# A change to a kernel

A Trainium2 kernel in raw Bass. Each change is traced through the code before it is run; then its result is given, and at the end why.

## The inputs

From the reference program:

~~~python
D_MODEL = 1024
BATCH = 1
SEQ = 256
DEPTH = 2
CHUNK = 64
N_A_LAYERS = DEPTH // 2
N_B_LAYERS = DEPTH - N_A_LAYERS
EPS = 1e-6
MA_HEADS = 8
MA_QK = 64
MA_V = D_MODEL // MA_HEADS
MA_CONV = 4
MA_QK_COLS = 2 * MA_HEADS * MA_QK
MA_PROJ = MA_QK_COLS + 2 * D_MODEL + 2 * MA_HEADS
SB_HEADS = 16
SB_DIM = D_MODEL // SB_HEADS
SB_BLOCK = 128
PEER_HEADS = 8
PEER_NKEYS = 128
PEER_EXPERTS = PEER_NKEYS * PEER_NKEYS
PEER_QDIM = 256
PEER_TOPK = 16
PEER_BLOCK = 128
N_EVEN = (DEPTH + 1) // 2
N_ODD = DEPTH // 2
DIFF_HEADS = 4
DIFF_QK_DIM = 64
DIFF_V_DIM = 2 * DIFF_QK_DIM
ATTN_Q_BLOCK = 128
MOBA_HEADS = 4
MOBA_HEAD_DIM = 128
MOBA_BLOCK = 256
MOBA_TOPK = 3
MOBA_Q_CHUNK = 64
DIFF_QK_W = DIFF_HEADS * 2 * DIFF_QK_DIM
DIFF_V_W = DIFF_HEADS * DIFF_V_DIM
MOBA_W = MOBA_HEADS * MOBA_HEAD_DIM
HY_IN_W = 2 * DIFF_QK_W + DIFF_V_W + 3 * MOBA_W
HY_MIX_W = DIFF_V_W + MOBA_W
GLA_HEADS = 4
GLA_K_W = D_MODEL // 2
GLA_V_W = D_MODEL
GLA_DK = GLA_K_W // GLA_HEADS
LN_EPS = 1e-5
def setup_inputs(seed=0):
    out = dict(first_inputs(seed))
    for name, value in second_inputs(seed + 1).items():
        if name != "x":
            out[name + "_2"] = value
    return out
def setup_inputs(seed=0):
    import zlib
    import numpy as np
    out = dict(_drawn_inputs(seed))
    spreads = {}
    factors = {'ada_b': 3.009,
     'norm_mix_g': 5.918,
     'norm_ffn_g': 4.028,
     'ma_hnorm_g': 7.322,
     'kv_ada_b': 8.0,
     'kv_norm_g': 7.892,
     'k_norm_g': 8.0,
     'sb_q_norm_g': 8.0,
     'diff_lambda_2': 2.998,
     'diff_subln_2': 30.19,
     'gla_b_gate_2': 8.0,
     'gla_norm_2': 26.594}
    for name, (base, spread) in spreads.items():
        noise = np.random.default_rng([zlib.crc32(name.encode()), seed]).standard_normal(out[name].shape)
        drawn = base * np.exp(spread * noise) if base else spread * noise
        out[name] = jnp.asarray(drawn.astype(out[name].dtype))
    for name, factor in factors.items():
        out[name] = (out[name] * factor).astype(out[name].dtype)
    return out
~~~

## The kernel

This version passes the check below. Parts that the changes do not touch are left out, as marked.

~~~python
import numpy as np
import concourse.bass as bass
from concourse import mybir
from concourse.alu_op_type import AluOpType as ALU
from contextlib import ExitStack
D = 1024
T = 256
TB = T // 128
RING = 4
SPLITS = 3
EPS = 1e-6
LN_EPS = 1e-5
ALPHA = 4.0 ** 0.25
# ... lines 14 to 20 stand in the diff
SPLIT_BEFORE, SPLIT_AT, SPLIT_TILES = {}, {}, []
N_TILES = 0
for _name, _n in TILES:
    FIRST[_name] = N_TILES
# ... lines 25 to 32 left out
def build(nc, io, out):
# ... lines 34 to 40 left out
    with ctx:
        def sem(name):
            return ctx.enter_context(nc.semaphore(name))
# ... lines 44 to 47 left out
        ident = sbuf("ident", [128, 128])
        iota = sbuf("iota", [128, 128])
        stat = sbuf("stat", [128, 256])
# ... lines 51 to 61 left out
        rows = arena[:, 8 * T:8 * T + 3 * D].rearrange("p (r n) -> p r n", r=3)
        tok = arena[:, 8 * T + 3 * D:8 * T + 5 * D].rearrange("p (a n) -> p a n", a=TB)
        COMMON = 8 * T + 5 * D
        SHIFT, SCALE, GAIN = range(3)
# ... lines 66 to 81 left out
        class Chain:
            def __init__(self, eng, name):
                self.eng, self.sem, self.n = eng, sem(name), 0
            def __call__(self, *instructions):
# ... lines 86 to 88 left out
                self.eng.wait_ge(self.sem, self.n)
        after_dve = Chain(dve, "dve_step_done")
# ... lines 91 to 93 left out
        consts_in = sem("consts_in")
        x_in = sem("x_in")
        c_in = sem("c_in")
        bias_in = sem("bias_in")
        silu_c_ready = sem("silu_c_ready")
        mod_row_ready = sem("mod_row_ready")
# ... lines 100 to 106 stand in the diff
        src_ready = sem("src_ready")
        turned = sem("turned")
# ... lines 109 to 115 stand in the diff
        hidden_high = sem("hidden_high_ready")
        hidden_ready = sem("hidden_ready")
        gate_w_high = sem("gate_weight_high")
        gate_w_ready = sem("gate_weight_split")
        out_done = sem("out_done")
# ... lines 121 to 136 left out
        def rests_pool(t0, n):
            for t in range(t0, t0 + n):
                pool.wait_ge(high_ready, SPLIT_AT[t] + 1)
                w = split_w(t)
                pool.tensor_tensor(w[:, REST, :], ring[:, t % RING, :], w[:, HIGH, :].bitcast(fp32), ALU.subtract).then_inc(split_ready, 1)
# ... lines 142 to 151 left out
        def lin_cols(t, dst):
            pe.wait_ge(split_ready, SPLIT_AT[t] + 1)
            w = split_w(t)
            for c in range(8):
                mm = passes(dst, lambda part: w[:, part, c * 128:(c + 1) * 128], lambda part: hTsplit[:, part, c, :], c == 0, c == 7)
# ... lines 157 to 161 left out
        def gate_w_dve(n, src):
            dve.wait_ge(gate_w_high, n + 1)
            dve.tensor_tensor(gate_w(REST), src, gate_w(HIGH).bitcast(fp32), ALU.subtract).then_inc(gate_w_ready, 1)
        X_TURNS = {9: 4, 13: 5, 14: 6, 16: 7}
# ... lines 166 to 176 stand in the diff
                for q in range(4):
                    c = 4 * cg + q
                    mm = pe.transpose(ps[:, 4 + g, q * 128:(q + 1) * 128], src[:, tb, c * 128:(c + 1) * 128], ident[:])
                mm.then_inc(turned, 1)
        def turn_act(n, dst=hTsplit[:, HIGH]):
            for g in range(4):
                tb, cg = divmod(g, 2)
                act.wait_ge(turned, 4 * n + g + 1)
                act.activation(dst[:, 4 * cg:4 * cg + 4, tb * 128:(tb + 1) * 128],
                               ps[:, 4 + g, :].rearrange("p (q t) -> p q t", q=4), ACT.Copy).then_inc(turned_out, 1)
        def turn_rest_dve(n):
            for g in range(4):
                tb, cg = divmod(g, 2)
                part = lambda k: hTsplit[:, k, 4 * cg:4 * cg + 4, tb * 128:(tb + 1) * 128]
                dve.wait_ge(turned_out, 4 * n + g + 1)
                dve.tensor_tensor(part(REST), ps[:, 4 + g, :].rearrange("p (q t) -> p q t", q=4), part(HIGH).bitcast(fp32),
                                  ALU.subtract).then_inc(x_split_ready, 1)
# ... lines 194 to 197 left out
        ss = stat[:, 0:2]
        var = stat[:, 2:4]
        std = stat[:, 4:6]
        rstd = stat[:, 6:8]
        def std_act(k, n, src, dst):
# ... lines 203 to 222 stand in the diff
                dve.tensor_tensor(dst[:, tb], dst[:, tb], shift, ALU.add).then_inc(src_ready, 1)
        def gated_residual_dve(k, gate, tmp, done_tiles):
            dve.wait_ge(tiles_used, done_tiles)
            dve.wait_ge(gate_in, 16 * (k + 1))
# ... lines 227 to 256 stand in the diff
            pe.wait_ge(tile_full[t % RING], i * (16 * 16 // RING) + 16 * (t // RING + 1))
            for half in range(2):
# ... lines 259 to 261 left out
        def ada_row_pe(t0, bank, i=0):
            for c in range(8):
                ada_tile(t0 + c, c, bank, i)
        def ada_row_act(row, t0, bank, i=0):
            act.wait_ge(tiles_used, i * 16 + (t0 + 8))
            if row:
# ... lines 268 to 282 stand in the diff
                ada_row_pe(FIRST["ada_d"] + 8 * b, 2 * (b % 2), i)
            with pe.Fori(0, 2) as i:
# ... lines 285 to 287 left out
        def ada_d_act():
            with act.Fori(0, 2) as i:
                for b in range(2):
                    ada_row_act(6 + b, FIRST["ada_d"] + 8 * b, 2 * b, i)
            ada_row_act(10, FIRST["ada_d"] + 32, 0)
        def ada_pool(first_row, n_rows):
            with pool.Fori(0, n_rows) as i:
                pool.wait_ge(mod_row_ready, i + (first_row + 1))
                pool.dma_start(mods[bass.ds(i + first_row, 1), :], mod_row, accum_op=ALU.add).then_inc(mod_stored, 16)
        def load_rows(k):
            layer, second = divmod(k, 2)
            base = SHIFT_ROW[k]
            if k:
                pool.wait_ge(x_ready, k)
            for r in range(2):
                pool.wait_ge(mod_stored, 16 * (base + r + 1))
                pool.dma_start(rows[:, r, :], mods[base + r, :].partition_broadcast(128)).then_inc(rows_in, 16)
            gain = io["norm_ffn_g" if second else "norm_mix_g"]
            pool.dma_start(rows[:, GAIN, :], gain[layer, :].partition_broadcast(128)).then_inc(rows_in, 16)
        def load_gate(k, dst):
            row = GATE_ROW[k]
            pool.wait_ge(mod_stored, 16 * (row + 1))
            pool.dma_start(dst, mods[row, :].partition_broadcast(128)).then_inc(gate_in, 16)
# ... lines 311 to 313 left out
        def dense_pe(t0, n, before, jbefore):
# ... lines 315 to 332 left out
            def turn(i, first):
# ... lines 334 to 414 left out
        ml = Place()
# ... lines 416 to 434 left out
        def mlstm_pool():
# ... lines 436 to 438 left out
            for dst, src in ((ml_wg, io["ml_wg"]), (ml_bif, io["ml_bif"]), (ml_conv_w, io["ml_conv_w"]), (ml_mask, io["ml_mask"]),
                             (ml_sel, io["ml_sel"]), (ml_hnorm, io["ml_hnorm"].partition_broadcast(128))):
                pool.dma_start(dst, src).then_inc(ml_par, 16)
        def mlstm_pe():
# ... lines 443 to 469 left out
            def scores(h):
                c, p0 = h // 2, 64 * (h % 2)
                q, k = ml_qkT[p0:p0 + 64, c, :], ml_qkT[p0:p0 + 64, 4 + c, :]
                if h >= 2:
                    pe.wait_ge(ml_p_r, h - 1)
                pe.matmul(ps[:, 4 + h % 2, 0:T], k[:, 0:128], q, start=True, stop=True)
                pe.matmul(ps[:, 4 + h % 2, T:384], k[:, 128:T], q[:, 128:T], start=True, stop=True)
                pe.matmul(ps[:, 6 + h % 2, 0:T], ml_sel[:, h, :], ml_M, start=True, stop=True)
                pe.matmul(ps[:, 6 + h % 2, T:384], ml_sel[:, h, :], ml_M[:, 128:T], start=True, stop=True).then_inc(ml_sc, 1)
# ... lines 479 to 486 left out
            scores(0)
            for h in range(8):
                if h < 7:
                    scores(h + 1)
# ... lines 491 to 494 left out
            pe.wait_ge(mod_row_ready, 5)
# ... lines 496 to 501 stand in the diff
            highs_act(ML_T, 3)
            act.wait_ge(ml_fabs, 1)
            act.activation(ml_lnf, ml_lnf, ACT.Exp, scale=-1.0).then_inc(ml_exp, 1)
# ... lines 505 to 507 left out
            act.activation(ml_nm, ml_sum, ACT.Exp, scale=-1.0).then_inc(ml_nm_ready, 1)
# ... lines 509 to 532 left out
            def heads_out(h):
                act.wait_ge(ml_rd_r, h + 1)
                for tb in range(TB):
                    act.activation(ml_hh[:, tb, h, :], ps[:, 2 + h % 2, 129 * tb:129 * tb + 128], ACT.Copy,
                                   scale=ml_rd[:, h, tb:tb + 1]).then_inc(ml_hh_r, 1)
# ... lines 538 to 543 left out
            highs_act(FIRST["mlstm_out"], 3)
            std_act(1, 16, ml_stat[:, 1], ml_stat[:, 2])
# ... lines 546 to 554 stand in the diff
            dve.wait_ge(ml_gates, 1)
            dve.wait_ge(ml_par, 16 * 6)
            dve.wait_ge(ml_ones_set, 3)
            after_dve(dve.tensor_scalar(ml_i, ps[0:8, 6, 0:T], ml_bif[:, 0:1], None, ALU.add))
            after_dve(dve.tensor_scalar(ml_f, ps[0:8, 7, 0:T], ml_bif[:, 1:2], None, ALU.add))
            dve.scalar_tensor_tensor(out=ml_lnf, in0=ml_f, scalar=-1.0, in1=ml_f, op0=ALU.mult, op1=ALU.max).then_inc(ml_fabs, 1)
            dve.wait_ge(ml_ln, 1)
            after_dve(dve.scalar_tensor_tensor(out=ml_f, in0=ml_f, scalar=0.0, in1=ml_lnf, op0=ALU.min, op1=ALU.subtract))
            after_dve(dve.tensor_tensor_scan(ml_F, ml_one, ml_f, 0.0, ALU.mult, ALU.add))
            after_dve(dve.tensor_tensor(ml_u, ml_i, ml_F, ALU.subtract))
            after_dve(dve.tensor_tensor_scan(ml_M, ml_zero, ml_u, 0.0, ALU.add, ALU.max))
            dve.tensor_tensor(ml_sum, ml_F, ml_M, ALU.add).then_inc(ml_msum, 1)
            for c in range(8):
# ... lines 568 to 572 left out
                for tap in range(1, 4):
                    last = dve.scalar_tensor_tensor(out=y[:, tap:T], in0=raw[:, 0:T - tap], scalar=ml_conv_w[:, c, 3 - tap:4 - tap],
# ... lines 575 to 577 left out
                last.then_inc(ml_conv, 1)
            def arg(h):
                dve.wait_ge(ml_sc, h + 1)
                dve.tensor_tensor(ml_arg[:, h % 2], ps[:, 6 + h % 2, 0:384], ml_mask, ALU.add).then_inc(ml_arg_r, 1)
# ... lines 582 to 587 left out
            def rden(h):
# ... lines 589 to 594 left out
                dve.reciprocal(ml_rd[:, h], ml_rd[:, h]).then_inc(ml_rd_r, 1)
# ... lines 596 to 607 left out
            dve.tensor_scalar(ml_stat[:, 1], ml_stat[:, 0], 1.0 / 128, EPS, ALU.mult, ALU.add).then_inc(var_ready, 1)
# ... lines 609 to 613 left out
            dve.wait_ge(std_ready, 2)
# ... lines 615 to 640 left out
        def peer_pool(l):
            pool.wait_ge(x_ready, 2 * l + 1)
# ... lines 643 to 649 left out
        def onehots_pool(l):
            pool.wait_ge(pr_cols_out, 2 * (l + 1))
            def turn(i, first):
# ... lines 653 to 656 left out
                for a in range(1, 8, 2):
                    onehots_free(pool, l, a, i, first)
                    pool.tensor_tensor(stat[:, 112 + a:113 + a], iota[:, 0:1], iota[:, 0:1], ALU.add)
                    for k in range(2):
                        at = 2 * a + k
                        last = pool.tensor_scalar(pr_ohj[:, a % 4, k, :], iota[:], pr_turn_j[:, at:at + 1], None, ALU.is_equal)
# ... lines 663 to 669 left out
        def peer_pe(l, turn, tq, t0):
            if l == 0:
                ada_row_pe(FIRST["ada_c"], 4)
                pe.wait_ge(mod_row_ready, 6)
# ... lines 674 to 717 left out
            pe.wait_ge(mod_row_ready, 14 if l else 11)
            pe.wait_ge(pr_routed, 64 * (l + 1))
            dense_pe(t0, 128, SPLIT_BEFORE[f"peer{l}"], 128 * l)
        def peer_act(l, turn, k_sq, tq, t0):
# ... lines 722 to 751 left out
            with act.Fori(0, 16) as i:
                for a in range(4):
                    act.wait_ge(pr_built, i * 8 + (128 * l + 2 * a + 2))
                    act.activation(routing[:, bass.ds(i * 16 + 4 * a, 4), :], ps[:, 4 + a, :].rearrange("p (k j) -> p k j", k=4),
# ... lines 756 to 764 stand in the diff
                after_dve(*[f(tb) for tb in range(TB)])
            def top16(src, spare, val, idx):
# ... lines 767 to 771 left out
            for s in range(16):
                dve.wait_ge(pr_s_out, 16 * l + s + 1)
                top16(lambda tb: pr_s[:, s % 2, tb], lambda tb: pr_s2[:, tb], lambda tb: pr_val[:, tb, s], lambda tb: pr_idx[:, tb, s])
                dve.memset(stat[:, 253:254], 0.0).then_inc(pr_topped, 1)
# ... lines 776 to 785 left out
            dve.tensor_tensor(e, g, g[:, :, 0].unsqueeze(2).broadcast_to([128, 16, 16]), ALU.subtract).then_inc(pr_exp_in, 1)
# ... lines 787 to 804 left out
            def onehots(i, first):
                for a in range(8):
                    onehots_free(dve, l, a, i, first)
                    for k in range(2):
                        at = 2 * a + k
                        last = dve.tensor_scalar(pr_ohi[:, a % 4, k, :], iota[:], chosen(0, at, 1, i, first), chosen(2, at, 1, i, first),
                                                 ALU.is_equal, ALU.mult)
                    if a % 2 == 0:
                        last = dve.tensor_tensor(pr_ohj[:, a % 4], iota[:].unsqueeze(1).broadcast_to([128, 2, 128]),
                                                 chosen(1, 2 * a, 2, i, first).unsqueeze(2).broadcast_to([128, 2, 128]), ALU.is_equal)
                    last.then_inc(pr_onehots, 1)
# ... lines 816 to 826 left out
        sb_kvtok = sb(TB, D)
        sb_rows = sb(3, D)
# ... lines 829 to 835 left out
        (sb_par, sb_rows_in, sb_ev, sb_z, sb_az, sb_exp, sb_l, sb_lm_r, sb_cum, sb_ca_r, sb_a_r, sb_pv, sb_o_r) = (sem("sb_" + s) for s in (
# ... lines 837 to 839 left out
        def sb_rows_pool():
            pool.wait_ge(x_ready, 2)
            for r in range(2):
                pool.dma_start(sb_rows[:, r, :], mods[KV_ROW + r, :].partition_broadcast(128)).then_inc(sb_rows_in, 16)
            pool.dma_start(sb_rows[:, 2, :], io["kv_norm_g"].partition_broadcast(128)).then_inc(sb_rows_in, 16)
        def sb_pool():
            for dst, src in ((sb_kg, io["k_norm_g"].partition_broadcast(128)), (sb_qg, io["sb_q_norm_g"].partition_broadcast(128)),
                             (sb_neg, io["sb_neg"]), (sb_bias, io["sb_bias"]), (sb_tri, io["sb_tri"]), (sb_one, io["ones"])):
                pool.dma_start(dst, src).then_inc(sb_par, 16)
        def sb_pe():
            ada_row_pe(FIRST["ada_e"], 4)
            pe.wait_ge(mod_row_ready, 12)
# ... lines 852 to 909 left out
        def sb_act():
# ... lines 911 to 915 left out
            def out_of_psum(dst, bank, used):
                act.wait_ge(tiles_used, used)
                for tb in range(TB):
                    act.activation(dst[:, tb], ps[:, bank + 2 * tb:bank + 2 * tb + 2, :].rearrange("p a b -> p (a b)"), ACT.Copy).then_inc(sb_ev, 1)
# ... lines 920 to 930 left out
            def softplus(heads):
# ... lines 932 to 936 left out
                for h in heads:
                    act.wait_ge(sb_az, h + 1)
                    act.activation(sb_abs[:, h % 2], sb_abs[:, h % 2], ACT.Exp, scale=-1.0).then_inc(sb_exp, 1)
# ... lines 940 to 956 left out
            for tb in range(TB):
                act.activation(sb_out[:, tb], ps[:, 4 + 2 * tb:6 + 2 * tb, :].rearrange("p a b -> p (a b)"), ACT.Copy).then_inc(src_ready, 1)
# ... lines 959 to 969 stand in the diff
            for n, (src, seen) in enumerate(((sb_k, 0), (sb_q, 4))):
                for tb in range(TB):
                    dve.wait_ge(sb_ev, seen + tb + 1)
                    after_dve(dve.tensor_tensor(sb_sq[:, tb], src[:, tb], src[:, tb], ALU.mult))
                    after_dve(dve.tensor_reduce(sb_stat[:, 0, 32 * n + 16 * tb:32 * n + 16 * tb + 16],
                                                sb_sq[:, tb].rearrange("p (h v) -> p h v", h=16), AX.X, ALU.add))
                if n == 0:
                    turn_rest_dve(4)
            dve.tensor_scalar(sb_stat[:, 1], sb_stat[:, 0], 1.0 / 64, EPS, ALU.mult, ALU.add).then_inc(var_ready, 1)
            dve.wait_ge(std_ready, 5)
            after_dve(dve.reciprocal(sb_stat[:, 3], sb_stat[:, 2]))
            for n, (src, gain) in enumerate(((sb_k, sb_kg), (sb_q, sb_qg))):
                for tb in range(TB):
# ... lines 983 to 985 left out
                    dve.tensor_tensor(v, v, gain.unsqueeze(1).broadcast_to([128, 16, 64]), ALU.mult).then_inc(src_ready, 1)
# ... lines 987 to 993 left out
            def log_part(h):
# ... lines 995 to 997 left out
                dve.scalar_tensor_tensor(out=sb_ca[:, h % 2], in0=ps[:, 2 + h % 2, 0:384], scalar=0.0, in1=sb_bias,
                                         op0=ALU.min, op1=ALU.add).then_inc(sb_ca_r, 1)
# ... lines 1000 to 1021 left out
        HY_T = FIRST["hy"]
# ... lines 1023 to 1025 left out
        def hy_pool():
            pool.wait_ge(x_ready, 4)
            for dst, src in ((hy_cd, io["cos_d"]), (hy_sd, io["sin_d"]), (hy_cm, io["cos_m"]), (hy_sm, io["sin_m"]), (hy_mask, io["hy_mask"]),
                             (hy_subln, io["diff_subln"].partition_broadcast(128)),
                             (hy_lam.rearrange("p a b -> p (a b)"), io["diff_lambda"].partition_broadcast(128))):
                pool.dma_start(dst, src).then_inc(hy_par, 16)
        def hy_pe():
# ... lines 1033 to 1042 left out
            def scores(u):
                kind, h, n = UNITS[u]
                for m in range(n):
                    i = MAP_AT[u, m]
                    bank = 2 * (u % 2) + m
                    if u >= 2:
                        pe.wait_ge(hy_nm_r, MAP_AT[u - 2, UNITS[u - 2][2] - 1] + 1)
                    if kind == "d":
                        q, k = hy_qkT[64 * m:64 * m + 64, h, :], hy_qkT[64 * m:64 * m + 64, 4 + h, :]
                    else:
                        q, k = hy_qkT[:, 8 + h, :], hy_qkT[:, 12 + h, :]
                    pe.matmul(ps[:, bank, 0:128], q[:, 0:128], k[:, 0:128], start=True, stop=True)
                    pe.matmul(ps[:, bank, 128:384], q[:, 128:T], k, start=True, stop=True).then_inc(hy_sc, 1)
            def turn(u):
# ... lines 1057 to 1063 left out
            def values(u):
# ... lines 1065 to 1069 left out
                v, w, o = hy_h[:, :, at:at + 128], hy_wT[:, u % 2], ps[:, 6 + u % 2, :]
                pe.matmul(o[:, 0:128], w[:, 0:128], v[:, 0], start=True, stop=True)
# ... lines 1072 to 1080 stand in the diff
            values(7)
            turn_pe(12, hy_o)
            turned_split(12)
            lin_rows(HY_T + 24, 0)
        def hy_act():
            highs_act(HY_T, 2)
            turn_act(9)
            highs_act(HY_T + 2, 1)
            for n in range(3):
                highs_act(HY_T + 8 * n + 3, 8 if n < 2 else 5)
                act.wait_ge(tiles_used, HY_T + 8 * n + 8)
# ... lines 1092 to 1098 left out
            def soft(u):
                kind, h, n = UNITS[u]
                scale = 64 ** -0.5 if kind == "d" else 128 ** -0.5
# ... lines 1102 to 1117 left out
            def outs(u):
# ... lines 1119 to 1122 left out
                for tb in range(TB):
                    scale = 1.0 if kind == "d" else hy_r[:, 2 * (u % 2), tb:tb + 1]
                    act.activation(hy_o[:, tb, at:at + 128], ps[:, 6 + u % 2, tb * 128:(tb + 1) * 128], ACT.Copy,
                                   scale=scale).then_inc(hy_o_r, 1)
# ... lines 1127 to 1134 left out
            outs(7)
            std_act(6, 8, hy_stat[:, 1], hy_stat[:, 2])
# ... lines 1137 to 1143 stand in the diff
            l4 = hy_lam.rearrange("p (a b) n -> p a b n", b=2)
            after_dve(dve.tensor_tensor(hy_lp, l4[:, :, 0, :], l4[:, :, 1, :], ALU.mult))
            dve.tensor_reduce(hy_l2[:, 0:2], hy_lp, AX.X, ALU.add).then_inc(hy_lam_in, 1)
            after_dve(dve.tensor_scalar(hy_subln, hy_subln, 1.0 - LAMBDA_INIT, None, ALU.mult))
            def rope(src, dst, cos, sin, n, half):
                v = src.rearrange("p (n a f) -> p n a f", n=n, a=2)
                o = dst.rearrange("p (n a f) -> p n a f", n=n, a=2)
# ... lines 1151 to 1158 left out
            for tb in range(TB):
                last = rope(hy_h[:, tb, 0:1024], hy_ropd[:, tb], hy_cd[:, tb], hy_sd[:, tb], 16, 32)
                last.then_inc(src_ready, 1)
                dve.wait_ge(src_ready, src_count(10) + tb + 1)
            dve.wait_ge(hy_ev, 6)
            for tb in range(TB):
                last = rope(hy_h[:, tb, 1536:2560], hy_ropm[:, tb], hy_cm[:, tb], hy_sm[:, tb], 8, 64)
                last.then_inc(src_ready, 1)
# ... lines 1167 to 1171 left out
            def maxima(u):
                kind, h, n = UNITS[u]
                scale = 64 ** -0.5 if kind == "d" else 128 ** -0.5
                for m in range(n):
# ... lines 1176 to 1181 left out
                    dve.tensor_scalar(hy_nm[:, b, 2:4], hy_nm[:, b, 0:2], -scale, None, ALU.mult).then_inc(hy_nm_r, 1)
            def weigh(u):
# ... lines 1184 to 1187 left out
                if kind == "m":
                    dve.memset(stat[:, 251:252], 0.0).then_inc(hy_w_r, 1)
                    dve.memset(stat[:, 250:251], 0.0).then_inc(hy_r_r, 1)
# ... lines 1191 to 1200 left out
                dve.memset(stat[:, 251:252], 0.0).then_inc(hy_w_r, 1)
                dve.memset(stat[:, 250:251], 0.0).then_inc(hy_r_r, 1)
# ... lines 1203 to 1208 left out
            for tb in range(TB):
                o = hy_o[:, tb, 0:512]
                after_dve(dve.tensor_tensor(hy_sq[:, tb], o, o, ALU.mult))
                after_dve(dve.tensor_reduce(hy_stat[:, 0, 4 * tb:4 * tb + 4], hy_sq[:, tb].rearrange("p (h v) -> p h v", h=4), AX.X, ALU.add))
            dve.tensor_scalar(hy_stat[:, 1], hy_stat[:, 0], 1.0 / 128, 1e-5, ALU.mult, ALU.add).then_inc(var_ready, 1)
            dve.wait_ge(std_ready, 7)
            after_dve(dve.reciprocal(hy_stat[:, 3], hy_stat[:, 2]))
            for tb in range(TB):
                o = hy_o[:, tb, 0:512].rearrange("p (h v) -> p h v", h=4)
# ... lines 1218 to 1224 stand in the diff
                pool.dma_start(dst[:, r, :], io[name][k // 2, :].partition_broadcast(128)).then_inc(rows_in, 16)
        def mlp_pe(n, turn):
# ... lines 1227 to 1240 stand in the diff
        gl_low = gl(T, parts=16)
        gl_q, gl_k, gl_b, gl_one = gl(4, T), gl(4, T), gl(4, T), gl(T)
# ... lines 1243 to 1247 left out
        gl_ln_rows = gl_qd[:, 0:2]
        gl_pd, gl_po = gl(2, T), gl(2, 128)
        gl_o = gl(TB, D)
        gl_stat = gl(4, TB * 4)
# ... lines 1252 to 1255 left out
        GL_T = FIRST["gla"]
        def gla_pool():
            pool.wait_ge(x_ready, 6)
            pool.memset(gl_one, 1.0).then_inc(gl_one_set, 1)
            for dst, src in ((gl_wl, io["gla_low"]), (gl_wu, io["gla_up"]), (gl_bg, io["gla_bg"]), (gl_mask, io["gla_mask"]),
                             (gl_norm, io["gla_norm"].partition_broadcast(128))):
                pool.dma_start(dst, src).then_inc(gl_par, 16)
        def gla_pe():
# ... lines 1264 to 1286 left out
            def scores(h):
                if h >= 1:
                    pe.wait_ge(gl_p_r, h)
                    pe.wait_ge(gl_off, h)
                for lvl in range(GLA_LEVELS):
                    for b in range(2):
                        at = 256 * (lvl % 2) + 128 * b
                        if lvl < GLA_LEVELS - 1:
                            k, q = head(lvl + 1, gl_kd, h, 128 * b), head(lvl + 1, gl_qd, h, 128 * b)
                        else:
                            k, q = gl_k[:, h, 128 * b:128 * b + 128], gl_q[:, h, 128 * b:128 * b + 128]
                        pe.matmul(ps[:, lvl // 2, at:at + 128], k, q, start=True, stop=True)
                pe.matmul(ps[:, 4, 0:128], head(0, gl_kd, h, 0), head(0, gl_qd, h, 128), start=True, stop=True).then_inc(gl_att, 1)
# ... lines 1300 to 1317 left out
        def gla_act():
# ... lines 1319 to 1325 left out
            for c in range(8):
                act.wait_ge(tiles_used, GL_T + c + 1)
                dst = gl_q[:, c, :] if c < 4 else gl_k[:, c - 4, :]
                act.activation(dst, ps[:, 4 + c % 2, 0:T], ACT.Copy, scale=128 ** -0.5 if c < 4 else 1.0).then_inc(gl_qk, 1)
                high_act(GL_T + c + 3)
                if c < 4:
                    act.wait_ge(gl_abs, c + 1)
                    act.activation(gl_l[:, c % 2], gl_l[:, c % 2], ACT.Exp, scale=-1.0).then_inc(gl_exp, 1)
                    act.wait_ge(gl_exp, c + 1)
                    act.activation(gl_l[:, c % 2], gl_l[:, c % 2], ACT.Ln, bias=1.0).then_inc(gl_ln, 1)
            for lvl in range(GLA_LEVELS):
# ... lines 1337 to 1340 left out
                act.activation(d, d, ACT.Exp, scale=-1.0).then_inc(gl_e, 1)
                high_act(GL_T + 11 + lvl)
            act.wait_ge(tiles_used, GL_T + 16)
# ... lines 1344 to 1346 left out
            act.wait_ge(tiles_used, GL_T + 24)
# ... lines 1348 to 1359 left out
            for h in range(4):
                if h < 3:
# ... lines 1362 to 1371 stand in the diff
            gate_w_dve(1, gl_wl)
            turn_rest_dve(14)
            def logits(h):
                dve.wait_ge(gl_gd, h + 1)
                after_dve(dve.tensor_scalar(gl_g[:, h % 2], ps[:, 7, 0:T], gl_bg[:, h:h + 1], None, ALU.add))
# ... lines 1377 to 1387 left out
            def differences(lvl):
# ... lines 1389 to 1393 left out
                dve.tensor_tensor(d, b, edge, ALU.subtract).then_inc(gl_dec, 1)
            def decayed(lvl):
# ... lines 1396 to 1399 left out
                dve.memset(stat[:, 249:250], 0.0).then_inc(gl_qk_r, 1)
# ... lines 1401 to 1406 left out
            for h in range(4):
# ... lines 1408 to 1413 left out
                dve.tensor_reduce(gl_pd[:, h % 2], gl_m.rearrange("p l t -> p t l"), AX.X, ALU.add).then_inc(gl_p_r, 1)
# ... lines 1415 to 1417 left out
            for tb in range(TB):
                after_dve(dve.tensor_tensor(sq[:, tb], gl_o[:, tb], gl_o[:, tb], ALU.mult))
                after_dve(dve.tensor_reduce(gl_stat[:, 0, 4 * tb:4 * tb + 4], sq[:, tb].rearrange("p (h v) -> p h v", h=4), AX.X, ALU.add))
            dve.tensor_scalar(gl_stat[:, 1], gl_stat[:, 0], 1.0 / 256, 1e-5, ALU.mult, ALU.add).then_inc(var_ready, 1)
            dve.wait_ge(gl_vr, 4)
            for tb in range(TB):
# ... lines 1424 to 1436 stand in the diff
            eng.dma_start(x[:], io["x"]).then_inc(x_in, 16)
            eng.dma_start(c_col, io["c"]).then_inc(c_in, 16)
            for s in range(RING):
                eng.dma_start(ring[:, s, :], io["stream"][s]).then_inc(tile_full[s], 16)
            for name, n in TILES:
                t0 = FIRST[name]
                free, before = (split_ready, SPLIT_BEFORE[name]) if name in SPLIT_BEFORE else (tiles_used, t0)
                with eng.Fori(0, n // RING - (name == TILES[-1][0])) as i:
# ... lines 1445 to 1453 stand in the diff
            eng.dma_start(ident[:], io["ident"]).then_inc(consts_in, 16)
            eng.dma_start(iota[:], io["iota"]).then_inc(consts_in, 16)
            mlstm_pool()
# ... lines 1457 to 1464 stand in the diff
            peer_pool(0)
            rests_pool(FIRST["peer0q"], 2)
            ada_pool(5, 1)
            rests_pool(FIRST["peer0q"] + 2, 14)
            ada_pool(6, 5)
# ... lines 1470 to 1493 left out
            rests_pool(GL_T, 24)
            eng.wait_ge(gl_att, 4)
            ln_pool(2, gl_ln_rows)
            rests_pool(GL_T + 24, 8)
            ln_pool(3, rows)
            eng.wait_ge(mod_stored, 16 * 14)
        @block.tensor
        def _(eng):
            eng.wait_ge(consts_in, 32)
# ... lines 1503 to 1509 stand in the diff
            peer_pe(1, 8, FIRST["peer1q"], FIRST["peer1"])
            hy_pe()
            mlp_pe(0, 13)
            gla_pe()
            mlp_pe(1, 16)
        @block.scalar
# ... lines 1516 to 1531 stand in the diff
            eng.wait_ge(x_in, 16)
            mlstm_dve()
            peer_dve(0, 2, FIRST["peer0"])
# ... lines 1535 to 1543 stand in the diff
def col_tiles(w):
    n = w.shape[1] // 128
    return w.reshape(8, 128, n, 128).transpose(2, 1, 0, 3).reshape(-1, 128, D)
# ... lines 1547 to 1582 left out
def lay_out(a):
    hy, gla = a["hy_w_in_2"][0], a["gla_w_in_2"][0]
    ml = a["ma_w_in"][0]
    ada0, ada1 = (row_tiles(w).reshape(6, 8, 128, D) for w in a["ada_w"])
    kv_ada = row_tiles(a["kv_ada_w"]).reshape(2, 8, 128, D)
# ... lines 1588 to 1595 stand in the diff
        row_tiles(hy), row_tiles(a["hy_w_out_2"][0]),
        dense_tiles(col_tiles(a["ffn_w1_2"][0]), a["ffn_w2_2"][0].reshape(32, 128, D)),
        col_tiles(gla[:, :D]), row_tiles(gla[:, D:3 * D]), row_tiles(a["gla_w_out_2"][0]),
        dense_tiles(col_tiles(a["ffn_w1_2"][1]), a["ffn_w2_2"][1].reshape(32, 128, D)),
# ... lines 1600 to 1618 left out
def kernel(**inputs):
# ... lines 1620 to 1623 left out
    io = {k: nc.dram_tensor("in_" + k, v.shape, mybir.dt.float32, kind="ExternalInput").ap() for k, v in arrays.items()}
# ... lines 1625 to 1628 left out
~~~

## The check

Each version is built for the chip and then run in the instruction-level simulator with its race detector on. The run must end, and the outputs must be finite and agree with the reference within bounds. A version can fail by a data race, a semaphore race, a deadlock, NaN or inf, wrong values, a read of memory that it has not written, or a refusal by the build. The simulator fills memory that was never written with NaN and refuses most reads of bytes that still belong to an earlier tile.

## Change 1, to the kernel above

~~~diff
--- before.py
+++ after.py
@@ -14,7 +14,7 @@
 HIDE = 1e30
 LAMBDA_INIT = 0.2
 GLA_LEVELS = 8
-TILES = [("ada_a", 16), ("mlstm", 24), ("ada_b", 24), ("mlstm_out", 8), ("ada_c", 8), ("peer0q", 16), ("ada_d", 40), ("peer0", 256),
+TILES = [("ada_a", 24), ("mlstm", 24), ("ada_b", 16), ("mlstm_out", 8), ("ada_c", 8), ("peer0q", 16), ("ada_d", 40), ("peer0", 256),
          ("ada_e", 8), ("sb", 16), ("ada_f", 8), ("sb_q", 8), ("sb_out", 8), ("peer1q", 16), ("ada_g", 8), ("peer1", 256),
          ("hy", 32), ("mlp0", 64), ("gla", 32), ("mlp1", 64)]
 FIRST = {}
@@ -100,7 +100,10 @@
         mod_stored = sem("mod_stored")
         rows_in = sem("rows_in")
         gate_in = sem("gate_in")
+        x_half = sem("x_first_half_ready")
         x_ready = sem("x_ready")
+        ln_var = sem("ln_var_ready")
+        ln_std = sem("ln_std_ready")
         squares_ready = sem("squares_ready")
         var_ready = sem("var_ready")
         std_ready = sem("std_ready")
@@ -109,7 +112,6 @@
         turned_out = sem("turned_out")
         high_ready = sem("weight_high_ready")
         split_ready = sem("weight_split_ready")
-        x_high_ready = sem("hT_high_ready")
         x_split_ready = sem("hT_split_ready")
         activated_ready = sem("activated_ready")
         product_ready = sem("product_ready")
@@ -166,11 +168,11 @@
         def src_count(n):
             return 2 * (n - sum(m < n for m in X_TURNS))
         def turn_pe(n, src):
-            if n in X_TURNS:
-                pe.wait_ge(x_ready, X_TURNS[n])
             for g in range(4):
                 tb, cg = divmod(g, 2)
-                if cg == 0 and n not in X_TURNS:
+                if cg == 0 and n in X_TURNS:
+                    pe.wait_ge(x_ready if tb else x_half, X_TURNS[n])
+                elif cg == 0:
                     pe.wait_ge(src_ready, src_count(n) + tb + 1)
                 if g == 0 and n >= 1:
                     pe.wait_ge(turned_out, 4 * n)
@@ -203,20 +205,21 @@
             act.wait_ge(var_ready, k + 1)
             act.activation(dst, src, ACT.Sqrt).then_inc(std_ready, 1)
         def rms_act(k, k_sq, junk):
-            if k:
-                act.wait_ge(x_ready, k)
-            else:
-                act.wait_ge(x_in, 16)
-            for tb in range(TB):
+            act.activation(stat[:, 8:9], ident[:, 0:1], ACT.Sqrt)
+            for tb in range(TB):
+                if k:
+                    act.wait_ge(x_ready if tb else x_half, k)
                 act.activation(junk[:, tb], x[:, tb], ACT.Square, accum_out=ss[:, tb:tb + 1]).then_inc(squares_ready, 1)
             std_act(k_sq, 2, var, std)
-        def rms_dve(k, k_sq):
+        def rms_dve(k, k_sq, scale, gain):
             dve.wait_ge(squares_ready, 2 * (k + 1))
             dve.tensor_scalar(var, ss, 1.0 / D, EPS, ALU.mult, ALU.add).then_inc(var_ready, 1)
+            scale_dve(scale, gain)
             dve.wait_ge(std_ready, k_sq + 1)
             after_dve(dve.reciprocal(rstd, std))
-        def modulate_dve(dst, shift, scale, gain):
+        def scale_dve(scale, gain):
             after_dve(dve.scalar_tensor_tensor(out=scale, in0=scale, scalar=1.0, in1=gain, op0=ALU.add, op1=ALU.mult))
+        def modulate_dve(dst, shift, scale):
             for tb in range(TB):
                 after_dve(dve.scalar_tensor_tensor(out=dst[:, tb], in0=x[:, tb], scalar=rstd[:, tb:tb + 1], in1=scale,
                                                    op0=ALU.mult, op1=ALU.mult))
@@ -227,30 +230,27 @@
             for tb in range(TB):
                 y = ps[:, 2 * tb:2 * tb + 2, :].rearrange("p a b -> p (a b)")
                 after_dve(dve.tensor_tensor(tmp[:, tb], y, gate, ALU.mult))
-                last = dve.tensor_tensor(x[:, tb], x[:, tb], tmp[:, tb], ALU.add)
-                if tb < TB - 1:
-                    after_dve(last)
-            last.then_inc(x_ready, 1)
-        def layer_norm_dve(k, k_sq, done_tiles, g, b):
+                dve.tensor_tensor(x[:, tb], x[:, tb], tmp[:, tb], ALU.add).then_inc(x_ready if tb else x_half, 1)
+        def ln_act(k):
+            for tb in range(TB):
+                act.wait_ge(ln_var, 2 * k + tb + 1)
+                act.activation(std[:, tb:tb + 1], var[:, tb:tb + 1], ACT.Sqrt).then_inc(ln_std, 1)
+        def layer_norm_dve(k, done_tiles, g, b):
             bn = stat[:, 16:40].rearrange("p (a b c) -> p a b c", a=2, b=2)
             agg = stat[:, 40:44].rearrange("p (a b) -> p a b", a=2)
+            dve.wait_ge(rows_in, 16 * (12 + 2 * (k + 1)))
             dve.wait_ge(tiles_used, done_tiles)
             for tb in range(TB):
                 y = ps[:, 2 * tb:2 * tb + 2, :].rearrange("p a b -> p (a b)")
                 after_dve(dve.scalar_tensor_tensor(out=x[:, tb], in0=x[:, tb], scalar=ALPHA, in1=y, op0=ALU.mult, op1=ALU.add))
                 after_dve(dve.bn_stats(bn[:, tb, 0, :], x[:, tb, 0:512]), dve.bn_stats(bn[:, tb, 1, :], x[:, tb, 512:1024]))
                 after_dve(dve.bn_aggr(agg[:, tb], bn[:, tb].rearrange("p a b -> p (a b)")))
-            dve.tensor_scalar(var, agg[:, :, 1], LN_EPS, None, ALU.add).then_inc(var_ready, 1)
-            dve.wait_ge(std_ready, k_sq + 1)
-            after_dve(dve.reciprocal(rstd, std))
-            dve.wait_ge(rows_in, 16 * (12 + 2 * (k + 1)))
-            for tb in range(TB):
-                after_dve(dve.tensor_scalar(x[:, tb], x[:, tb], agg[:, tb, 0:1], rstd[:, tb:tb + 1], ALU.subtract, ALU.mult))
-                after_dve(dve.tensor_tensor(x[:, tb], x[:, tb], g, ALU.mult))
-                last = dve.tensor_tensor(x[:, tb], x[:, tb], b, ALU.add)
-                if tb < TB - 1:
-                    after_dve(last)
-            last.then_inc(x_ready, 1)
+                dve.tensor_scalar(var[:, tb:tb + 1], agg[:, tb, 1:2], LN_EPS, None, ALU.add).then_inc(ln_var, 1)
+                after_dve(dve.scalar_tensor_tensor(out=x[:, tb], in0=x[:, tb], scalar=agg[:, tb, 0:1], in1=g, op0=ALU.subtract, op1=ALU.mult))
+                dve.wait_ge(ln_std, 2 * k + tb + 1)
+                after_dve(dve.reciprocal(rstd[:, tb:tb + 1], std[:, tb:tb + 1]))
+                dve.scalar_tensor_tensor(out=x[:, tb], in0=x[:, tb], scalar=rstd[:, tb:tb + 1], in1=b,
+                                         op0=ALU.mult, op1=ALU.add).then_inc(x_ready if tb else x_half, 1)
         c_col = stat[:, 64:72]
         silu_c = stat[:, 72:80]
         def ada_tile(t, c, bank, i=0):
@@ -268,15 +268,15 @@
                 act.wait_ge(mod_stored, i * 32 + 16 * row)
             act.activation(mod_row, ps[0:1, bank:bank + 2, :].rearrange("p a b -> p (a b)"), ACT.Copy).then_inc(mod_row_ready, 1)
         def ada_b_pe(h):
-            if h >= 6:
+            if h >= 4:
                 return
-            if h % 2 == 0 and h:
-                pe.wait_ge(mod_row_ready, 2 + h // 2)
+            if h == 2:
+                pe.wait_ge(mod_row_ready, 4)
             for n in range(4 * h, 4 * h + 4):
                 ada_tile(FIRST["ada_b"] + n, n % 8, 0)
         def ada_b_act(h):
-            if h < 6 and h % 2:
-                ada_row_act(2 + h // 2, FIRST["ada_b"] + 8 * (h // 2), 0)
+            if h < 4 and h % 2:
+                ada_row_act(3 + h // 2, FIRST["ada_b"] + 8 * (h // 2), 0)
         def ada_d_pe():
             def row(b, i):
                 pe.wait_ge(mod_row_ready, i * 2 + (5 + b))
@@ -496,6 +496,8 @@
             lin_rows(FIRST["mlstm_out"], 0)
         def mlstm_act():
             rms_act(0, 0, tok)
+            for r in range(3):
+                ada_row_act(r, FIRST["ada_a"] + 8 * r, 2 * r)
             act.wait_ge(ml_par, 16 * 6)
             gate_w_act(ml_wg)
             turn_act(0)
@@ -546,9 +548,9 @@
             turn_act(1)
             highs_act(FIRST["mlstm_out"] + 3, 5)
         def mlstm_dve():
-            rms_dve(0, 0)
             dve.wait_ge(rows_in, 16 * 3)
-            modulate_dve(tok, rows[:, SHIFT], rows[:, SCALE], rows[:, GAIN])
+            rms_dve(0, 0, rows[:, SCALE], rows[:, GAIN])
+            modulate_dve(tok, rows[:, SHIFT], rows[:, SCALE])
             dve.wait_ge(ml_par, 16 * 6)
             gate_w_dve(0, ml_wg)
             turn_rest_dve(0)
@@ -756,9 +758,9 @@
                                    ACT.Copy).then_inc(pr_routed, 1)
             dense_act(t0, 128, SPLIT_BEFORE[f"peer{l}"], 128 * l, ACT.Gelu)
         def peer_dve(l, k_sq, t0):
-            rms_dve(2 * l + 1, k_sq)
             dve.wait_ge(rows_in, 16 * (12 if l else 6))
-            modulate_dve(tok, rows[:, SHIFT], rows[:, SCALE], rows[:, GAIN])
+            rms_dve(2 * l + 1, k_sq, rows[:, SCALE], rows[:, GAIN])
+            modulate_dve(tok, rows[:, SHIFT], rows[:, SCALE])
             turn_rest_dve(8 if l else 2)
             dve.wait_ge(pr_par, 32 * (l + 1))
             def both(f):
@@ -959,11 +961,12 @@
             turn_act(7)
             highs_act(FIRST["sb_out"] + 3, 5)
         def sb_dve():
-            rms_dve(2, 3)
             dve.wait_ge(sb_rows_in, 16 * 3)
-            modulate_dve(sb_kvtok, sb_rows[:, 0], sb_rows[:, 1], sb_rows[:, 2])
+            rms_dve(2, 3, sb_rows[:, 1], sb_rows[:, 2])
+            modulate_dve(sb_kvtok, sb_rows[:, 0], sb_rows[:, 1])
             dve.wait_ge(rows_in, 16 * 9)
-            modulate_dve(tok, rows[:, SHIFT], rows[:, SCALE], rows[:, GAIN])
+            scale_dve(rows[:, SCALE], rows[:, GAIN])
+            modulate_dve(tok, rows[:, SHIFT], rows[:, SCALE])
             turn_rest_dve(3)
             dve.wait_ge(sb_par, 16 * 6)
             after_dve(dve.tensor_scalar(sb_qg, sb_qg, 0.125, None, ALU.mult))
@@ -1072,9 +1075,10 @@
                 pe.matmul(o[:, 128:T], w[:, 128:T], v[:, 0], start=True, stop=False)
                 pe.matmul(o[:, 128:T], w[:, T:384], v[:, 1], start=False, stop=True).then_inc(hy_pv, 1)
             scores(0)
+            scores(1)
             for u in range(8):
-                if u < 7:
-                    scores(u + 1)
+                if u < 6:
+                    scores(u + 2)
                 turn(u)
                 if u:
                     values(u - 1)
@@ -1137,7 +1141,7 @@
             highs_act(HY_T + 24, 3)
             turn_act(12)
             highs_act(HY_T + 27, 5)
-            std_act(7, 2, var, std)
+            ln_act(0)
         def hy_dve():
             turn_rest_dve(9)
             dve.wait_ge(hy_par, 16 * 7)
@@ -1218,7 +1222,7 @@
                 after_dve(dve.tensor_tensor(o, o, hy_stat[:, 3, 4 * tb:4 * tb + 4].unsqueeze(2).broadcast_to([128, 4, 128]), ALU.mult))
                 dve.tensor_tensor(o, o, hy_subln.unsqueeze(1).broadcast_to([128, 4, 128]), ALU.mult).then_inc(src_ready, 1)
             turn_rest_dve(12)
-            layer_norm_dve(0, 7, HY_T + 32, rows[:, 0], rows[:, 1])
+            layer_norm_dve(0, HY_T + 32, rows[:, 0], rows[:, 1])
         def ln_pool(k, dst):
             pool.wait_ge(x_ready, 4 + k)
             for r, name in enumerate(("ln_mix_g", "ln_mix_b") if k % 2 == 0 else ("ln_ffn_g", "ln_ffn_b")):
@@ -1227,14 +1231,14 @@
             turn_pe(turn, x)
             turned_split(turn)
             dense_pe(FIRST[f"mlp{n}"], 32, SPLIT_BEFORE[f"mlp{n}"], 256 + 32 * n)
-        def mlp_act(n, turn, k_sq):
+        def mlp_act(n, turn):
             turn_act(turn)
             dense_act(FIRST[f"mlp{n}"], 32, SPLIT_BEFORE[f"mlp{n}"], 256 + 32 * n, ACT.Relu)
-            std_act(k_sq, 2, var, std)
-        def mlp_dve(n, turn, k_sq):
+            ln_act(2 * n + 1)
+        def mlp_dve(n, turn):
             turn_rest_dve(turn)
             dense_dve(FIRST[f"mlp{n}"], 32, SPLIT_BEFORE[f"mlp{n}"], 256 + 32 * n, lambda j, i: activated[:, j % 3, :])
-            layer_norm_dve(2 * n + 1, k_sq, FIRST[f"mlp{n}"] + 64, rows[:, 0], rows[:, 1])
+            layer_norm_dve(2 * n + 1, FIRST[f"mlp{n}"] + 64, rows[:, 0], rows[:, 1])
         gl = Place(8 * T, ARENA)
         gl_wl, gl_wu, gl_bg = gl(8, 16), gl(512, parts=16), gl(4)
         gl_mask, gl_norm = gl(GLA_LEVELS, 128), gl(256)
@@ -1362,10 +1366,10 @@
                     off(h + 1)
                 outs(h)
             highs_act(GL_T + 24, 3)
-            std_act(9, 8, gl_stat[:, 1], gl_stat[:, 2])
+            std_act(7, 8, gl_stat[:, 1], gl_stat[:, 2])
             turn_act(15)
             highs_act(GL_T + 27, 5)
-            std_act(10, 2, var, std)
+            ln_act(2)
         def gla_dve():
             dve.wait_ge(gl_par, 16 * 5)
             dve.wait_ge(gl_one_set, 1)
@@ -1424,13 +1428,13 @@
                 r = gl_r[:, tb].rearrange("p (h v) -> p h v", h=4)
                 after_dve(dve.tensor_tensor(r, r, gl_norm.unsqueeze(1).broadcast_to([128, 4, 256]), ALU.mult))
                 after_dve(dve.tensor_tensor(gl_o[:, tb], gl_o[:, tb], gl_r[:, tb], ALU.mult))
-            dve.wait_ge(std_ready, 10)
+            dve.wait_ge(std_ready, 8)
             after_dve(dve.reciprocal(gl_stat[:, 3], gl_stat[:, 2]))
             for tb in range(TB):
                 o = gl_o[:, tb].rearrange("p (h v) -> p h v", h=4)
                 dve.tensor_tensor(o, o, gl_stat[:, 3, 4 * tb:4 * tb + 4].unsqueeze(2).broadcast_to([128, 4, 256]), ALU.mult).then_inc(src_ready, 1)
             turn_rest_dve(15)
-            layer_norm_dve(2, 10, GL_T + 32, gl_ln_rows[:, 0], gl_ln_rows[:, 1])
+            layer_norm_dve(2, GL_T + 32, gl_ln_rows[:, 0], gl_ln_rows[:, 1])
         block = ctx.enter_context(nc.Block())
         @block.sync
         def _(eng):
@@ -1445,9 +1449,10 @@
                     for s in range(RING):
                         eng.wait_ge(free, i * RING + (before + s + 1))
                         eng.dma_start(ring[:, s, :], io["stream"][bass.ds(i * RING + (t0 + RING + s), 1), :, :].rearrange("a p n -> p (a n)")).then_inc(tile_full[s], 16)
-            eng.wait_ge(x_ready, 8)
-            eng.dma_start(out.rearrange("b (a p) n -> p (b a) n", p=128), x[:]).then_inc(out_done, 16)
-            eng.wait_ge(out_done, 16)
+            for tb in range(TB):
+                eng.wait_ge(x_ready if tb else x_half, 8)
+                eng.dma_start(out.rearrange("b (a p) n -> p (b a) n", p=128)[:, tb], x[:, tb]).then_inc(out_done, 16)
+            eng.wait_ge(out_done, 16 * TB)
         @block.gpsimd
         def _(eng):
             eng.dma_start(mods, io["ada_bias"]).then_inc(bias_in, 16)
@@ -1457,8 +1462,9 @@
             eng.wait_ge(bias_in, 16)
             ada_pool(0, 2)
             load_rows(0)
+            ada_pool(2, 1)
             rests_pool(ML_T, 24)
-            ada_pool(2, 3)
+            ada_pool(3, 2)
             load_gate(0, ml_gate)
             rests_pool(FIRST["mlstm_out"], 8)
             load_rows(1)
@@ -1503,7 +1509,8 @@
             eng.wait_ge(silu_c_ready, 1)
             ada_row_pe(FIRST["ada_a"], 0)
             ada_row_pe(FIRST["ada_a"] + 8, 2)
-            eng.wait_ge(mod_row_ready, 2)
+            ada_row_pe(FIRST["ada_a"] + 16, 4)
+            eng.wait_ge(mod_row_ready, 3)
             mlstm_pe()
             peer_pe(0, 2, FIRST["peer0q"], FIRST["peer0"])
             sb_pe()
@@ -1516,16 +1523,16 @@
         def _(eng):
             eng.wait_ge(c_in, 16)
             eng.activation(silu_c, c_col, ACT.Silu).then_inc(silu_c_ready, 1)
-            ada_row_act(0, FIRST["ada_a"], 0)
-            ada_row_act(1, FIRST["ada_a"] + 8, 2)
+            eng.wait_ge(x_in, 16)
+            eng.wait_ge(consts_in, 32)
             mlstm_act()
             peer_act(0, 2, 2, FIRST["peer0q"], FIRST["peer0"])
             sb_act()
             peer_act(1, 8, 5, FIRST["peer1q"], FIRST["peer1"])
             hy_act()
-            mlp_act(0, 13, 8)
+            mlp_act(0, 13)
             gla_act()
-            mlp_act(1, 16, 11)
+            mlp_act(1, 16)
         @block.vector
         def _(eng):
             eng.wait_ge(consts_in, 32)
@@ -1535,9 +1542,9 @@
             sb_dve()
             peer_dve(1, 5, FIRST["peer1"])
             hy_dve()
-            mlp_dve(0, 13, 8)
+            mlp_dve(0, 13)
             gla_dve()
-            mlp_dve(1, 16, 11)
+            mlp_dve(1, 16)
 def row_tiles(w):
     n = w.shape[1] // D
     return w.reshape(8, 128, n, D).transpose(2, 0, 1, 3).reshape(-1, 128, D)
@@ -1588,8 +1595,8 @@
     mod_rows = np.concatenate([ada0, ada1[:2], kv_ada, ada1[2:]], 0).reshape(14 * 8, 128, D)
     bias0, bias1 = a["ada_b"].reshape(2, 6, D)
     parts = [
-        mod_rows[0:16],
-        col_tiles(ml[:, :D]), row_tiles(ml[:, D:3 * D]), mod_rows[16:40], row_tiles(a["ma_w_out"][0]),
+        mod_rows[0:24],
+        col_tiles(ml[:, :D]), row_tiles(ml[:, D:3 * D]), mod_rows[24:40], row_tiles(a["ma_w_out"][0]),
         mod_rows[40:48], col_tiles(a["peer_w_q"][0]), mod_rows[48:88], peer_tiles(a["peer_u"][0], a["peer_v"][0]),
         mod_rows[88:96], row_tiles(a["kv_w"]), mod_rows[96:104], row_tiles(a["sb_w_q"][0]), row_tiles(a["sb_w_out"][0]),
         col_tiles(a["peer_w_q"][1]), mod_rows[104:112], peer_tiles(a["peer_u"][1], a["peer_v"][1]),
~~~

### Trace

1. Hunks in order.
 - TILES: `ada_a` 16 to 24, `ada_b` 24 to 16.
 - New semaphores `x_half`, `ln_var`, `ln_std`; `x_high_ready` removed.
 - `turn_pe`: the wait splits into `x_half` for tb 0 and `x_ready` for tb 1.
 - `rms_act`: adds a Sqrt into `stat[:, 8:9]` from `ident`, and drops the `x_in` wait. `rms_dve`: runs `scale_dve` between the `var_ready` increment and the `std_ready` wait.
 - `gated_residual_dve` and `layer_norm_dve`: increment per half; `ln_act` is new; the `rows_in` wait moves to the front.
 - `ada_b_pe`/`ada_b_act`: two rows instead of three.
 - `mlstm_act`: three `ada_row_act` calls after `rms_act`, banks 0, 2, 4.
 - `mlstm_dve`, `peer_dve`, `sb_dve`: the rows wait goes before `rms_dve`.
 - `hy_pe`: scores run two units ahead, banks 0-3.
 - `std_ready` indices renumbered in hy, gla and mlp.
 - Sync: output stored in two halves. Pool: `ada_pool(0, 2)`, `load_rows(0)`, `ada_pool(2, 1)`, later `ada_pool(3, 2)`. PE: third ada row into bank 4, then `mod_row_ready` 3. ACT: the two early `ada_row_act` calls removed, `x_in` and `consts_in` waits added. `lay_out` slices 0:24 and 24:40.

2. Tile stream. 24 + 24 + 16 = 64, as 16 + 24 + 24 was, so `mlstm_out` keeps its first tile. The parts are `mod_rows[0:24]` and `mod_rows[24:40]`, 24 and 16 tiles, which match TILES. Both lengths divide by RING = 4. Rows: `ada_a` gives rows 0, 1, 2; `ada_b` gives 3 and 4. `ada_b_act(h)` uses `3 + h // 2` for h = 1 and 3: rows 3 and 4, first tiles +0 and +8. Counts agree.

3. `ada_b_pe`: h = 0, 1 make tiles 0..7 of row 3; at h = 2 the wait is `mod_row_ready` 4, which is row 3 evacuated from bank 0. After h = 3, the later `pe.wait_ge(mod_row_ready, 5)` still stands. This order is complete.

4. Start of the kernel, ACT. The queue is now: wait `c_in` 16; Silu with `silu_c_ready`; wait `x_in` 16; wait `consts_in` 32; then `mlstm_act`, whose first call is `rms_act(0, 0, tok)`. With k = 0 this issues the Sqrt of `ident[:, 0:1]`, two Squares (`squares_ready` reaches 2), then `std_act(0, 2, var, std)`, whose line is `act.wait_ge(var_ready, k + 1)`: it needs `var_ready` 1. The three `ada_row_act(r, ...)` calls stand after that in the same queue.

5. Who raises `var_ready` to 1? The printed first source is `rms_dve`: `dve.tensor_scalar(var, ss, ...).then_inc(var_ready, 1)`. The DVE queue is: `consts_in`, `x_in`, then `mlstm_dve`. There the new first line is `dve.wait_ge(rows_in, 16 * 3)`, and only after it comes `rms_dve(0, 0, rows[:, SCALE], rows[:, GAIN])`. So `var_ready` 1 needs `rows_in` 48.

6. Who raises `rows_in` to 48? `load_rows(0)` on Pool: for r = 0, `pool.wait_ge(mod_stored, 16 * (base + r + 1))`, then two row DMAs and the gain DMA, 16 each, 48 in all. The gain DMA is third in the queue, behind both waits. `ln_pool` also increments it, but far later in the same Pool queue. Could anything earlier raise it? The Pool block's start prints the `ada_bias` DMA (semaphore `bias_in`), ident, iota, `mlstm_pool` (its DMAs on semaphore `ml_par`), then the `bias_in` wait and `ada_pool(0, 2)`. None of these touches `rows_in`, and `sb_rows_pool` has its own `sb_rows_in`.

7. Who raises `mod_stored`? `ada_pool(0, 2)`: at i = 0 `pool.wait_ge(mod_row_ready, i + (first_row + 1))` = 1, then the accumulating DMA increments `mod_stored`. Nothing is stored before `mod_row_ready` 1.

8. Who raises `mod_row_ready` to 1? The increment is on ACT, in `ada_row_act`: `act.activation(mod_row, ps[0:1, bank:bank + 2, :]...).then_inc(mod_row_ready, 1)`. The first call was in the scalar block before `mlstm_act` and has been removed; the first call is now the loop behind `rms_act`. Could ACT pass the blocked wait? No: the Trainium skill's TensorE page states that ACT's queue is strict FIFO, and the wait sits in ACT's own instruction stream. The Square and Sqrt before it do not touch `mod_row_ready`.

9. The cycle is therefore: ACT at `var_ready` >= 1 (value 0), DVE at `rows_in` >= 48 (value 0), Pool at `mod_row_ready` >= 1 (value 0). PE issues rows 0, 1, 2 into banks 0-1, 2-3, 4-5 and stops at `eng.wait_ge(mod_row_ready, 3)`. In the old order the ada rows came before `mlstm_act`, and `rms_dve` raised `var_ready` before the rows wait; either of the two kept the chain open, and both are changed.

10. Does the same shape recur in `peer_dve`? There `load_rows(1)` takes `mod_stored` of rows produced before `peer_act` or by it; the line of `SHIFT_ROW`, which gives these rows, is left out, so this is undecided. It is not reached anyway.

11. Layer norm. `ln_act(k)` waits `ln_var` 2k + 1 and 2k + 2, and DVE increments in that order for k = 0..3; `ln_std` mirrors it. The algebra (x - mean)·g·rstd + b equals the old one. `reciprocal` is followed through `after_dve`. `std_ready` numbering: hy has index 6 (count 7), gla now index 7 and DVE waits 8. These agree.

12. `hy_pe`: `scores(u + 2)` before `turn(u)` rewrites banks `2 * (u % 2) + m` after only `hy_nm_r` of unit u. Does the exponential in `soft(u)` read those PSUM banks, or an SBUF copy? Lines 1102 to 1117 and 1176 to 1181 are left out, so a race there stays open. It comes far later in the kernel.

13. Output: two DMAs of 16 each and a wait for 32; `x_half` and `x_ready` each reach 8 (four residuals, four norms). Both counts hold.

14. Weighing. The three-way wait of steps 4 to 9 depends on no timing, occurs at the first layer and involves only printed lines. The possible PSUM race in hy lies behind it. The forecast is that the run stops in the first RMS norm, with ACT, DVE and Pool waiting on each other and PE and the stream DMAs stalled behind them.

Verdict before the run: it deadlocks (chance of passing: 2 in 100).

### Result

The version deadlocked.

~~~text
DeadlockException: Deadlock detected!
simulate(): machine quiescent with 7 timeline(s) still parked — deadlock:
  Core 0: PL waits for ACT, ACT waits for DVE, DVE waits for PL.
  The program has branches, so an instruction said to be still to come may never run.
  Core 0: PL is stuck at I-14684 (FusedRegOps, just before kernel.py:296): mod_row_ready (Sem112) is 0 and must be >= 1. ACT I-8416 (Activation, kernel.py:269) would add 1, but comes 1 instruction after I-8414, where ACT is stuck; 11 more instructions would add to it.
  Core 0: ACT is stuck at I-8414 (Activation, kernel.py:206): var_ready (Sem121) is 0 and must be >= 1. DVE I-10843 (TensorScalarPtr, kernel.py:216) would add 1, but comes 1 instruction after I-10842, where DVE is stuck; 7 more instructions would add to it.
  Core 0: DVE is stuck at I-10842 (EventSemaphore, just before kernel.py:216): rows_in (Sem114) is 0 and must be >= 48. PL I-1060 (DMACopy, kernel.py:304) would add 16, but comes 4 instructions after I-14684, where PL is stuck; 19 more instructions would add to it.
  Core 0: PE is stuck at I-1743 (EventSemaphore, just before kernel.py:181): mod_row_ready (Sem112) is 0 and must be >= 3. ACT I-8416 (Activation, kernel.py:269) would add 1, but comes 1 instruction after I-8414, where ACT is stuck; 11 more instructions would add to it.
  Core 0: SP is stuck at I-14589 (FusedRegOps, just before kernel.py:1451): weight_split_ready (Sem127) is 0 and must be >= 1. PL I-1074 (TensorTensor, kernel.py:143) would add 1, but comes 13 instructions after I-14684, where PL is stuck; 319 more instructions would add to it.
~~~

## Trying a fix

Steps 4 to 9 found this cycle: ACT at `var_ready` 0, DVE at `rows_in` 0 of 48, Pool at `mod_row_ready` 0. DVE must raise `var_ready` first; each rows wait therefore moves inside `rms_dve`, just before `scale_dve`, also for `peer_dve` and `sb_dve`.

~~~diff
--- before.py
+++ after.py
@@ -212,7 +212,8 @@
                 act.activation(junk[:, tb], x[:, tb], ACT.Square, accum_out=ss[:, tb:tb + 1]).then_inc(squares_ready, 1)
             std_act(k_sq, 2, var, std)
-        def rms_dve(k, k_sq, scale, gain):
+        def rms_dve(k, k_sq, loaded, count, scale, gain):
             dve.wait_ge(squares_ready, 2 * (k + 1))
             dve.tensor_scalar(var, ss, 1.0 / D, EPS, ALU.mult, ALU.add).then_inc(var_ready, 1)
+            dve.wait_ge(loaded, count)
             scale_dve(scale, gain)
             dve.wait_ge(std_ready, k_sq + 1)
@@ -549,6 +550,5 @@
             highs_act(FIRST["mlstm_out"] + 3, 5)
         def mlstm_dve():
-            dve.wait_ge(rows_in, 16 * 3)
-            rms_dve(0, 0, rows[:, SCALE], rows[:, GAIN])
+            rms_dve(0, 0, rows_in, 16 * 3, rows[:, SCALE], rows[:, GAIN])
             modulate_dve(tok, rows[:, SHIFT], rows[:, SCALE])
             dve.wait_ge(ml_par, 16 * 6)
@@ -759,6 +759,5 @@
             dense_act(t0, 128, SPLIT_BEFORE[f"peer{l}"], 128 * l, ACT.Gelu)
         def peer_dve(l, k_sq, t0):
-            dve.wait_ge(rows_in, 16 * (12 if l else 6))
-            rms_dve(2 * l + 1, k_sq, rows[:, SCALE], rows[:, GAIN])
+            rms_dve(2 * l + 1, k_sq, rows_in, 16 * (12 if l else 6), rows[:, SCALE], rows[:, GAIN])
             modulate_dve(tok, rows[:, SHIFT], rows[:, SCALE])
             turn_rest_dve(8 if l else 2)
@@ -962,6 +961,5 @@
             highs_act(FIRST["sb_out"] + 3, 5)
         def sb_dve():
-            dve.wait_ge(sb_rows_in, 16 * 3)
-            rms_dve(2, 3, sb_rows[:, 1], sb_rows[:, 2])
+            rms_dve(2, 3, sb_rows_in, 16 * 3, sb_rows[:, 1], sb_rows[:, 2])
             modulate_dve(sb_kvtok, sb_rows[:, 0], sb_rows[:, 1])
             dve.wait_ge(rows_in, 16 * 9)
~~~

DVE now needs only `squares_ready` 2 to raise `var_ready`, so ACT reaches its ada rows, Pool stores them and `rows_in` reaches 48 before `scale_dve`. No count changes, and the scale is still computed before the `std_ready` wait. The open risk is hidden behind the first stop: `scores(u + 2)` ahead of `turn(u)` in `hy_pe` rests on left-out readers of the score banks or their copies. Passing is somewhat likelier than not. Chance of passing: 69 in 100.

The patched version passed the check.

The run confirms that the cycle is gone and that no later fault stops the check; the patched version was not run on a chip. The patch cures the fault and gives up only the place of the moved rows waits ahead of the `var_ready` increment. "DVE must raise `var_ready` first" is too strong: the `ada_row_act` loop ahead of `rms_act` would also open the ring. The `peer_dve` and `sb_dve` hunks were not tested alone.

## Why change 1 failed

The deciding rule comes from the code, and the message confirms it: each engine's stream stops at an unmet wait, and here every increment that would meet one stands behind another such wait. Before the change, either the early `ada_row_act` calls or the later rows wait was enough. A chip would hang too, since the Trainium skill on debugging hangs names unsatisfiable semaphore waits as a cause (not run).

The trace in hindsight. The forecast was right, and steps 4 to 9 decided it. One line of step 1 is false in part: only gla's `std_ready` index is renumbered (9 to 7, its DVE wait 10 to 8), while in hy and mlp the layer norm's `std_act` is replaced by `ln_act` and hy keeps index 6, as step 11 says. Nothing in steps 4 to 9 rests on it. Step 10 left `peer_dve` open on left-out lines; the patched version moves that wait as well, so the result does not settle whether it alone would have hung. Step 12 left a PSUM race in `hy_pe` open on left-out lines; the patched version keeps `scores(u + 2)` and the simulator reported no race, which settles nothing about a chip.

To carry over. When a wait is hoisted above an increment, or an increment is moved behind a wait, list the increments that each wait now stands in front of and follow those semaphores round all engines until a source is free or the ring closes.
